# A change to a kernel

A Trainium2 kernel in raw Bass. Each change is traced through the code before it is run; then its result is given, and at the end why.

## The inputs

From the reference program:

~~~python
D_MODEL = 1024
BATCH = 1
SEQ = 512
DEPTH = 2
N_MIXERS = 2
S5_GROUP = 16
S5_GROUPS = D_MODEL // S5_GROUP
S5_STATE = 64
N_HEADS = 16
HEAD_DIM = D_MODEL // N_HEADS
IDX_HEADS = 8
IDX_DIM = 64
TOPK_MAX = 256
Q_BLOCK = 128
ROPE_THETA = 10000.0
D_FF = ((8 * D_MODEL // 3 + 255) // 256) * 256
N_S5 = (DEPTH + 1) // 2
N_DSA = DEPTH // 2
DSA_PROJ = 3 * D_MODEL + IDX_HEADS * IDX_DIM + IDX_DIM + IDX_HEADS
EPS = 1e-6
DEPTH_2 = 1
ATT_HEADS = 8
ATT_HEAD_DIM = 64
ATT_WIDTH = ATT_HEADS * ATT_HEAD_DIM
ATT_PATTERNS = ((128, 1), (512, 4), (2048, 16))
ATT_BLOCK = 128
SSD_HEADS = 8
SSD_HEAD_DIM = 64
SSD_WIDTH = SSD_HEADS * SSD_HEAD_DIM
SSD_GROUPS = 2
SSD_STATE = 128
SSD_CHUNK = 128
SSD_CONV_CH = SSD_WIDTH + 2 * SSD_GROUPS * SSD_STATE
DT_MIN = 0.001
DT_MAX = 0.1
LRU_WIDTH = 512
LRU_BLOCKS = 8
LRU_BLOCK_W = LRU_WIDTH // LRU_BLOCKS
LRU_C = 8.0
CONV_WIDTH = 4
D_MIX = ATT_WIDTH + SSD_WIDTH + LRU_WIDTH
NORM_EPS = 1e-6
SSD_NORM_EPS = 1e-5
def setup_inputs(seed=0):
    out = dict(first_inputs(seed))
    for name, value in second_inputs(seed + 1).items():
        if name != "x":
            out[name + "_2"] = value
    return out
def setup_inputs(seed=0):
    import zlib
    import numpy as np
    out = dict(_drawn_inputs(seed))
    spreads = {}
    factors = {'s5_lambda_re': 52.363,
     'dsa_q_norm': 8.0,
     'dsa_k_norm': 8.0,
     'ssd_conv_b_2': 5.132,
     'ssd_d_2': 4.4,
     'ssd_norm_2': 2.91,
     'lru_ba_2': 64.0,
     'lru_bx_2': 57.412,
     'lru_conv_b_2': 3.732,
     'norm_ffn_2': 3.263}
    for name, (base, spread) in spreads.items():
        noise = np.random.default_rng([zlib.crc32(name.encode()), seed]).standard_normal(out[name].shape)
        drawn = base * np.exp(spread * noise) if base else spread * noise
        out[name] = jnp.asarray(drawn.astype(out[name].dtype))
    for name, factor in factors.items():
        out[name] = (out[name] * factor).astype(out[name].dtype)
    return out
~~~

## The kernel

This version passes the check below. Parts that the changes do not touch are left out, as marked.

~~~python
import math
from contextlib import ExitStack
from itertools import count
import numpy as np
import concourse.bass as bass
from concourse import mybir
F32 = mybir.dt.float32
F32R = mybir.dt.float32r
ALU = mybir.AluOpType
ACT = mybir.ActivationFunctionType
AX_X = mybir.AxisListType.X
P = 128
D = 1024
T = 512
KT = D // P
TB = T // P
# ... lines 17 to 21 left out
NH, HD, IH = 16, 64, 8
TOPK = 128
SSD_EPS = 1e-5
AH, SH, SG, SN = 8, 8, 2, 128
XT, LT, CW = 8, 4, 4
# ... lines 27 to 30 left out
NC = T // CH
# ... lines 32 to 38 left out
R = 4
LOOK = 3
# ... lines 41 to 68 left out
def dilated_bias():
# ... lines 70 to 73 left out
    bias = -slopes[:, None, None] * dist + np.log(np.maximum(count, 1))
# ... lines 75 to 81 left out
PHASES = {"glu": 2 * KT, "gu0": 2 * FT, "down0": FT, "dsa": 4 * 7 + 1, "wo": KT, "gu1": 2 * FT, "down1": FT,
          "mix": 33, "out": 12, "gu2": 2 * FT, "down2": FT}
FIRST = dict(zip(PHASES, np.cumsum([0, *PHASES.values()]).tolist()))
N_UNITS = sum(PHASES.values())
def build(nc, d, out):
    ctx = ExitStack()
    with ctx:
        def sem(name):
            return ctx.enter_context(nc.semaphore(name))
        base = (nc.sbuf_base + 63) // 64 * 64
        end = nc.sbuf_usable_end
        def at(name, shape, offset, dt=F32):
            return nc.alloc_sbuf_tensor_at(name, [P, *shape], dt, offset=offset)
        KB = 1024
        RAW, HI, LO = base, base + 16 * KB, base + 32 * KB
        X = base + 48 * KB
        CST = X + 16 * KB
        SCR = CST + 4 * KB
        HT = SCR + 12 * KB
        BIGR = HT + 32 * KB
# ... lines 102 to 118 left out
        ps = ctx.enter_context(nc.psum_tensor("ps", [P, 8, T], F32))
        def const(name):
            return cst[:, CONST_AT[name]:CONST_AT[name] + CONST_WIDTH[name]]
        ident, ones, eps = const("ident"), const("ones"), const("eps")
        raw_landed = [sem(f"raw_landed{s}") for s in range(R)]
        hi_ready = sem("w_hi_ready")
        lo_ready = sem("w_lo_ready")
        unit_used = sem("unit_used")
        consts_landed = sem("consts_landed")
        def after(s, before=0):
            return lambda n: (s, n + before)
        def unit(k, it=None, per=R):
# ... lines 131 to 133 left out
        def load_units(sp, phase, view, after_head=None):
            n0, n = FIRST[phase], PHASES[phase]
            head = n % R if n0 else R
            def load(k, src, it=None):
                slot, number, _ = unit(k, it)
                if it is not None or k >= R:
                    sp.wait_ge(lo_ready, number - (R - 1))
                sp.dma_start(raw[slot][:], src).then_inc(raw_landed[slot], 16)
            for u in range(head):
                load(n0 + u, view[u])
            if after_head:
                after_head(sp)
            if n - head:
                with sp.Fori(0, (n - head) // R) as it:
                    for u in range(R):
                        load(n0 + head + u, view[bass.ds(it * R + (head + u), 1)].rearrange("a p n -> p (a n)"), it)
            assert (n - head) % R == 0
        def split_hi(act, k, it=None, per=R):
            if it is None and k >= N_UNITS:
                return
            slot, number, use = unit(k, it, per)
            act.wait_ge(raw_landed[slot], use * 16)
# ... lines 156 to 171 stand in the diff
            pe.matmul(o, wh, al, start=False, stop=False)
            return pe.matmul(o, wl, ah, start=False, stop=stop)
        def root_reciprocal(dve, out, m, t):
            dve.reciprocal(out, out)
# ... lines 176 to 187 left out
        braw = at("s5_b", [2, G * GH], RING + 1 * KB)
        craw = at("s5_c", [2, G * GH], RING + 9 * KB)
        bbar = at("s5_bbar", [2, G * GH], RING + 17 * KB)
        NT9 = (CH + 1) * G * 4
        pw = [at(f"s5_pw{n}", [CH + 1, G], RING + 25 * KB + NT9 * n) for n in range(7)]
        turn, pw_re, pw_im, pw_ims, pw_re2, pw_imn, wave = pw
# ... lines 194 to 228 left out
        S = {n: sem("s5_" + n) for n in (
# ... lines 230 to 233 left out
        toep_landed = [sem(f"s5_toep_landed{n}") for n in range(2)]
# ... lines 235 to 240 left out
        def s5_sync(sp):
# ... lines 242 to 249 left out
            def shift_taps(e, p, use):
                sp.wait_ge(S["conv_ready"], e + 1)
                sp.wait_ge(S["y_done"], e * 2 + 2)
# ... lines 253 to 267 left out
        def s5_gpsimd(pool):
# ... lines 269 to 299 left out
            def states_out(e, p):
                gs = bass.ds(e * QG, QG)
                pool.wait_ge(S["y_done"], e * 2 + 2)
# ... lines 303 to 321 left out
        def s5_scalar(act):
# ... lines 323 to 328 left out
            act.activation(small[:, 0, :], log_dt, ACT.Exp).then_inc(S["dt"], 1)
            act.wait_ge(S["turn"], 1)
# ... lines 331 to 347 left out
            act.activation(rstd5[:], sumsq[:], ACT.Sqrt, bias=eps, scale=1.0 / D).then_inc(S["std"], 1)
            act.drain().then_inc(S["prologue"], 1)
            def angles(e, p):
# ... lines 351 to 357 left out
                act.activation(cos_t[p][:], cos_t[p][:], ACT.Copy, scale=-2.0, bias=1.0).then_inc(S["half_ready"], 1)
# ... lines 359 to 361 left out
                act.wait_ge(S["y_done"], e * 2 + 2)
                act.activation(u_q[p][:], xs[:, bass.ds(e * QG, QG), :], ACT.Copy).then_inc(S["u_copied"], 1)
            def gelu(e, p):
# ... lines 365 to 369 left out
                act.activation(h_hi[:, bass.ds(e, 1), :], t32[p][:].unsqueeze(1), ACT.Copy).then_inc(S["yhi_ready"], 1)
# ... lines 371 to 384 left out
            def outputs(e):
                act.wait_ge(S["yT_ready"], e + 1)
                for b in range(QG // 4):
                    act.wait_ge(S["y_done"], e * 2 + (b + 5))
# ... lines 389 to 410 left out
        def s5_vector(dve):
# ... lines 412 to 438 left out
            dve.tensor_scalar(turn[:], turn[:], 0.5, -0.5, ALU.min, ALU.max).then_inc(S["turn"], 1)
# ... lines 440 to 452 left out
            a1, den, t0, t1, qr, qi, t2, t3 = (small[:, n, :] for n in range(5, 13))
# ... lines 454 to 505 left out
            def low(e, p):
                dve.wait_ge(S["yhi_ready"], e + 1)
                at_ = bass.ds(e, 1)
                dve.tensor_tensor(h_lo[:, at_, :], t32[p][:].unsqueeze(1), h_hi[:, at_, :].bitcast(F32), ALU.subtract)\
                    .then_inc(S["ylo_ready"], 1)
            def recurrence(e, p):
                dve.wait_ge(S["half_ready"], e + 3)
                dve.wait_ge(S["w_ready"], e + 3)
                n1 = NC - 1
# ... lines 515 to 517 left out
                dve.tensor_tensor(ztmp[:, :, 1:NC], wsw[:, :, 0:n1], sin_t[p][:, :, 1:NC], ALU.mult).then_inc(S["w_free"], 1)
# ... lines 519 to 525 left out
                dve.wait_ge(S["y_done"], e * 2 + 2)
# ... lines 527 to 553 left out
        def s5_tensor(pe):
# ... lines 555 to 585 left out
            def outputs(e, p, use, between=None):
# ... lines 587 to 598 left out
                for g in range(QG):
                    last = pe.matmul(out_of(g), zout[p][:, g, :], wout[p][:, g, :, :], start=False, stop=g % 4 == 3)
                    if g % 4 == 3:
                        last.then_inc(S["y_done"], 1)
# ... lines 603 to 625 left out
        class Gated:
            scaled = sem("gate_scaled")
            gate_done = sem("gate_done")
            pair_done = sem("pair_done")
            part_hi = sem("part_hi")
            out_ready = sem("pair_ready")
# ... lines 632 to 667 left out
        def ffn_scalar(act, ph):
            with act.Fori(0, ph.pairs // 2) as it:
                for jj in range(2):
# ... lines 671 to 673 left out
                    act.wait_ge(ph.scaled, it * 2 + (ph.before - KT + jj + 1))
# ... lines 675 to 678 left out
        def ffn_vector(dve, ph):
            with dve.Fori(0, ph.pairs // 2) as it:
                for jj in range(2):
                    k = FIRST[ph.name] + 2 * jj
                    dve.wait_ge(unit_used, done(unit(k, it)[1]))
                    dve.tensor_tensor(sq[jj][:], ps[:, 2 * jj, :], spread[:], ALU.mult).then_inc(ph.scaled, 1)
# ... lines 685 to 691 left out
                    dve.tensor_tensor(hid_lo[:, at_, :], t32[jj][:].unsqueeze(1), hid_hi[:, at_, :].bitcast(F32),
                                      ALU.subtract).then_inc(ph.out_ready, 1)
# ... lines 694 to 720 left out
        class Rows:
            tile_done = sem("rows_tile_done")
            x_ready = sem("rows_x_ready")
            sq_ready = sem("rows_sq_ready")
            acc_ready = sem("rows_acc_ready")
# ... lines 726 to 729 left out
        LAST = 2
        def rows_tensor(pe, ph, banks):
            n0, n = FIRST[ph.name], ph.k_tiles
            def products(k, kt, o, it=None, start=False, stop=False):
                slot = k % R
                cols = slice(o * P, (o + 1) * P)
                if it is None:
                    ah, al = ph.src_hi[:, kt, :], ph.src_lo[:, kt, :]
                else:
                    one = bass.ds(it * R + kt, 1)
                    ah, al = (s[:, one, :].rearrange("p a t -> p (a t)") for s in (ph.src_hi, ph.src_lo))
                return mm3(pe, ps[:, o, :], w_hi[slot][:, cols], w_lo[slot][:, cols], ah, al, start, stop)
            def whole(kt, it=None):
                _, number, _ = unit(n0 + kt, it)
                pe.wait_ge(lo_ready, number + 1)
                pe.wait_ge(*ph.in_ready((kt if it is None else it * R + kt) + 1))
                for o, wait in banks if kt == 0 and it is None else [(o, None) for o in range(KT)]:
                    if wait is not None:
                        pe.wait_ge(*wait)
                    last = products(n0 + kt, kt, o, it, start=(kt == 0 and it is None))
                last.then_inc(unit_used, 1)
            head = (n - R) % R or R
            for kt in range(head):
                whole(kt)
            if n - R > head:
                with pe.Fori(0, (n - R - head) // R) as it:
                    for kt in range(R):
                        whole(head + kt, it)
            for kt in range(n - R, n - LAST):
                whole(kt)
            pe.wait_ge(lo_ready, n0 + n)
            pe.wait_ge(*ph.in_ready(n))
            for o in range(KT):
                for kt in range(n - LAST, n):
                    last = products(n0 + kt, kt, o, stop=(kt == n - 1))
                last.then_inc(ph.tile_done, 1)
            pe.drain().then_inc(unit_used, LAST)
        def rows_scalar(act, ph, nm=None):
            n0, n = FIRST[ph.name], ph.k_tiles
# ... lines 769 to 817 left out
        class Norm:
            sum_ready = sem("norm_sum_ready")
            mean_ready = sem("norm_mean_ready")
            std_ready = sem("norm_std_ready")
            rstd_ready = sem("norm_rstd_ready")
            rstd_spread = sem("norm_spread")
            hi_done = sem("norm_hi_done")
            h_ready = sem("norm_h_ready")
# ... lines 826 to 850 left out
        def norm_high(act, nm, o):
            act.activation(h_hi[:, o, :], xT[:, o, :], ACT.Copy, scale=gain_of(nm, o)).then_inc(nm.hi_done, 1)
        def norm_low(dve, nm, o):
            dve.wait_ge(nm.hi_done, nm.before + o + 1)
            dve.scalar_tensor_tensor(h_lo[:, o, :], xT[:, o, :], gain_of(nm, o), h_hi[:, o, :].bitcast(F32), ALU.mult, ALU.subtract)\
                .then_inc(nm.h_ready, 1)
        def glu_norm_scalar(act, nm, ph):
            act.wait_ge(unit_used, done(FIRST[ph.name] + PHASES[ph.name] - 1))
            for o in range(KT):
                act.wait_ge(ph.pair_done, ph.before + o + 3)
                norm_high(act, nm, o)
# ... lines 862 to 877 stand in the diff
                self.p_ready = sem(name + "_p_ready")
# ... lines 879 to 1004 stand in the diff
            o6[0] += -(-4 * int(np.prod(shape)) // 32) * 32
            assert o6[0] <= end, name
            return at(name, shape, off)
        qT = dsabuf("qT", [KT, T])
        kT = dsabuf("kT", [KT, T])
        val = dsabuf("val", [TB, D])
        raw_off = o6[0]
        rawp = [dsabuf(f"rawp{n}", [TB, GROUP]) for n in range(2)]
        rope_off = o6[0]
        rope_a = dsabuf("rope_a", [2, GROUP])
        rope_b = dsabuf("rope_b", [2, GROUP])
        qi_off = o6[0]
        qiT = dsabuf("qiT", [IH // 2, T])
        kiT = dsabuf("kiT", [T])
        kin = dsabuf("kin", [TB, 2 * HD])
# ... lines 1020 to 1025 stand in the diff
        nmax = dsabuf("nmax", [TB * NH])
        den = dsabuf("den", [TB * NH])
# ... lines 1028 to 1035 stand in the diff
            "par_landed", "raw_ready", "sums_ready", "std_ready", "roped", "tr_ready", "tr_evac", "rem_copied", "wi_scale", "rem_turned", "rem_ready",
            "ki_ready", "val_ready", "idx_ready", "relu_ready", "relu_used")}
        att1 = Attention("att1", NH, qT, kT, val,
                         lambda tb, h: const("causal") if tb == 0 else score[tb][:, 0:(tb + 1) * P], pr, pt, nmax, den, h_hi, h_lo)
# ... lines 1040 to 1044 left out
        RAWBUF = {g: n % 2 for n, g in enumerate(ROT)}
        n_dsa = FIRST["dsa"] if "dsa" in FIRST else 0
        def end_of(g):
            return n_dsa + UNIT_OF[g] + (0 if g == REM else 3)
        def project_narrow(pe, w0, width, copied, buf):
            slot, number, _ = unit(w0)
            pe.wait_ge(lo_ready, number + 1)
            for kt in range(KT):
                cols = slice(kt * P, kt * P + width)
# ... lines 1054 to 1081 left out
        def dsa_tensor(pe, nm):
# ... lines 1083 to 1107 left out
            for n in range(3 * IH):
                tb, h = 1 + n // IH, n % IH
                rows = slice(HD * (h % 2), HD * (h % 2 + 1))
                keys = (tb + 1) * P
# ... lines 1112 to 1117 left out
            for g, last, before in ((K0, Q1, Q0), (K1, K0, Q1), (V0, K1, K0)):
                pe.wait_ge(A["raw_ready"], ROT.index(before) + 1)
                if before != Q0:
                    pe.wait_ge(A["tr_evac"], 5 + 4 * (ROT.index(before) - 1))
                def turn_before():
                    pe.wait_ge(A["raw_ready"], ROT.index(last) + 1)
                    transposes(before)
                proj(g, aside=turn_before)
            pe.wait_ge(A["raw_ready"], ROT.index(K1) + 1)
            pe.wait_ge(A["tr_evac"], 5 + 4 * ROT.index(K0))
# ... lines 1128 to 1131 left out
            pe.wait_ge(A["tr_evac"], 5 + 4 * ROT.index(K1))
            attn_tensor(pe, att1, banks_free=(A["val_ready"], 2))
        def dsa_scalar(act, nm):
# ... lines 1135 to 1154 left out
            def tr_out(g):
                n = ROT.index(g)
                first = 4 * n + (1 if n else 0)
                for c in range(4):
                    act.wait_ge(A["tr_ready"], first + c + 1)
                    o = {QI: qiT[:, c, :], Q0: qT[:, c, :], Q1: qT[:, 4 + c, :], K0: kT[:, c, :], K1: kT[:, 4 + c, :]}[g]
                    act.activation(o, ps[:, 4 * HALF_T[g] + c, :], ACT.Copy).then_inc(A["tr_evac"], 1)
# ... lines 1162 to 1170 left out
            act.activation(relu[1][0:HD + IH, :], ps[0:HD + IH, 4, :], ACT.Copy).then_inc(A["rem_copied"], 1)
# ... lines 1172 to 1184 left out
            act.activation(kiT[:], ps[:, 4, :], ACT.Copy).then_inc(A["tr_evac"], 1)
            for n in range(3 * IH):
                tb = 1 + n // IH
                keys = (tb + 1) * P
# ... lines 1189 to 1191 left out
                act.activation(relu[n % 2][:, 0:keys], ps[:, 4 + n % 2, 0:keys], ACT.Relu).then_inc(A["relu_ready"], 1)
# ... lines 1193 to 1201 left out
            for half, g in ((0, V0), (1, V1)):
# ... lines 1203 to 1207 left out
                for tb in range(TB):
                    last = act.activation(val[:, tb, half * GROUP:(half + 1) * GROUP], ps[:, 4 * HALF[g] + tb, :], ACT.Copy,
                                          scale=factor(tb))
                last.then_inc(A["val_ready"], 1)
            attn_scalar(act, att1)
        def dsa_vector(dve, nm):
# ... lines 1214 to 1238 left out
            def head_sums(g):
                dve.wait_ge(A["raw_ready"], ROT.index(g) + 1)
# ... lines 1241 to 1243 left out
            def head_norm(g):
                dve.wait_ge(A["std_ready"], ROT.index(g))
# ... lines 1246 to 1272 left out
            for n in range(3 * IH):
                tb, h = 1 + n // IH, n % IH
                keys = (tb + 1) * P
# ... lines 1276 to 1281 left out
            def select(rounds):
                def one():
                    for tb in range(1, TB):
                        dve.max(top8[:, tb - 1, :], score[tb][:, 0:(tb + 1) * P])
                    dve.drain()
                    for tb in range(1, TB):
                        s = score[tb][:, 0:(tb + 1) * P]
                        dve.match_replace(s, top8[:, tb - 1, :], s, TAKEN)
                    dve.drain()
# ... lines 1291 to 1309 left out
            attn_vector(dve, att1)
        o7 = [BIGR]
        def mixbuf(name, shape, dt=F32):
            off = o7[0]
            o7[0] += -(-4 * int(np.prod(shape)) // 32) * 32
            assert o7[0] <= end, name
            return at(name, shape, off, dt)
        v2 = mixbuf("v2", [TB, GROUP])
        conv_off = o7[0]
        convT = mixbuf("convT", [XT + LT, T])
        gqk_off = o7[0]
        gqkT = mixbuf("gqkT", [12, T])
# ... lines 1322 to 1327 stand in the diff
        lvec = mixbuf("lvec", [3, LT])
        svec = mixbuf("svec", [3, SH])
        sp8 = mixbuf("sp8", [6, LT])
        factors = mixbuf("factors", [T])
# ... lines 1332 to 1334 left out
        nmax2, den2 = mixbuf("nmax2", [TB * AH]), mixbuf("den2", [TB * AH])
        lmat_off = o7[0]
        lmat = mixbuf("lmat", [SH, P])
        r4, i4 = at("r4", [LT, T], bias_off), at("i4", [LT, T], bias_off + 8 * KB)
        a4 = at("a4", [LT, T], SCR)
        asq = [at(f"asq{n}", [T], SCR + 8 * KB + 2 * KB * n) for n in range(2)]
        H2 = HT + 24 * KB
        xdt, xdec, ysk0, ysk1, prev, junk = (at(n, [GROUP], SCR + 2 * KB * m)
                                             for m, n in enumerate(("xdt", "xdec", "ysk0", "ysk1", "prev", "junk")))
        ysk = [ysk0, ysk1]
# ... lines 1345 to 1352 stand in the diff
        gT = gqkT[:, 0:LT, :]
        dt_cols = gqkT[:, 0, :]
        q2T, k2T = gqkT[:, 4:8, :], gqkT[:, 8:12, :]
        M = {n: sem("mix_" + n) for n in (
            "par_landed", "bias_landed", "factors", "scaled", "tap_ready", "conv_done", "silu_ready", "copied", "gelu_ready", "z_ready", "v_ready",
# ... lines 1358 to 1360 left out
            "y_std", "y_done", "yT_ready", "l_hi")}
        att2 = Attention("att2", AH, q2T, k2T, v2, lambda tb, h: abias[:, h, (TB - 1 - tb) * P:T], pr2, pt2, nmax2, den2, mix_hi, mix_lo)
        n_mix = FIRST["mix"]
# ... lines 1364 to 1383 left out
        def mix_tensor(pe, nm):
# ... lines 1385 to 1410 left out
            def gates_of(j0):
                pe.wait_ge(M["conv_done"], 4 + j0 + 2)
                for j in range(j0, j0 + 2):
                    for which in range(2):
                        if j >= 2:
                            pe.wait_ge(M["lru_gates"], 2 * (j - 2) + which + 1)
# ... lines 1417 to 1486 left out
                for h in range(SH):
                    last = pe.matmul(ps[:, 7, h * HD:(h + 1) * HD], lmat[:, h, :], xdt[:, h * HD:(h + 1) * HD], start=True, stop=True)
                last.then_inc(M["yd_ps"], 1)
            pe.wait_ge(M["y_ready"], TB)
# ... lines 1491 to 1499 stand in the diff
        def mix_scalar(act, nm):
            def tap(index, b, n):
                w = convw[:, index, :].rearrange("p a k -> p (a k)")
                act.wait_ge(M["scaled"], n)
                act.activation(convT[:, index, :].rearrange("p a t -> p (a t)"), t32[b % 2][:], ACT.Identity,
                               bias=w[:, CW:CW + 1], scale=w[:, CW - 1:CW]).then_inc(M["tap_ready"], 1)
            def split(u):
                split_hi(act, n_mix + u + LOOK)
# ... lines 1508 to 1514 left out
            act.activation(factors[:], ps[:, 7, :], ACT.Copy).then_inc(M["factors"], 1)
            for b in range(4):
                tap(bass.ds(XT + b, 1), b, b + 1)
            def sigmoids(j0):
                for j in range(j0, j0 + 2):
                    for which in range(2):
                        act.wait_ge(M["lru_ps"], 2 * j + which + 1)
                        act.activation((r4, i4)[which][:, j, :], ps[:, 4 + 2 * (j % 2) + which, :], ACT.Sigmoid,
                                       bias=lvec[:, which, j:j + 1]).then_inc(M["lru_gates"], 1)
# ... lines 1524 to 1531 left out
            act.activation(dt_cols[0:SH, :], ps[0:SH, 4, :], ACT.Copy).then_inc(M["dt_copied"], 1)
            act.wait_ge(M["lru_small"], 1)
            act.activation(sp8[:, 0, :], sp8[:, 0, :], ACT.Exp, scale=-1.0).then_inc(M["lru_e"], 1)
            act.activation(svec[:, 1, :], svec[:, 1, :], ACT.Exp).then_inc(M["lru_e"], 1)
# ... lines 1536 to 1539 left out
            act.activation(dts[:, 2, :], dts[:, 1, :], ACT.Exp, scale=-1.0).then_inc(M["dt_sum"], 1)
# ... lines 1541 to 1555 left out
            act.activation(tot[:], ps[:, 5, 0:TB * SH], ACT.Copy).then_inc(M["acs_out"], 1)
# ... lines 1557 to 1567 left out
            act.activation(dtdec[:], dtdec[:], ACT.Exp).then_inc(M["dec_out"], 1)
# ... lines 1569 to 1576 left out
            def group_roots(c):
                act.wait_ge(M["y_ready"], c + 1)
                if c:
                    act.wait_ge(M["y_done"], c)
# ... lines 1581 to 1583 left out
                act.activation(gstd[:], gsum[:], ACT.Sqrt, bias=const("eps_ssd"), scale=1.0 / 256).then_inc(M["y_std"], 1)
            for c in range(TB):
# ... lines 1586 to 1590 left out
                act.activation(btok[:], ps[:, 1, 0:SG * SN], ACT.Copy).then_inc(M["b_out"], 1)
                split(TILE0 + j + 1)
                act.wait_ge(M["seg_ready"], c + 1)
                act.activation(lmat[:], lmat[:], ACT.Exp).then_inc(M["L_exp"], 1)
# ... lines 1595 to 1602 left out
            for m in range(4):
                act.wait_ge(M["yT_ready"], m + 1)
                act.activation(mix_hi[:, 4 + m, :], ps[:, 4 + m, :], ACT.Copy).then_inc(M["l_hi"], 1)
            for j in range(LT):
                act.activation(mix_hi[:, 8 + j, :], xT3[:, j, :], ACT.Copy).then_inc(M["l_hi"], 1)
        def mix_vector(dve, nm):
# ... lines 1609 to 1611 left out
            def taps(index, bank, n, number):
# ... lines 1613 to 1616 left out
                dve.tensor_tensor(x[:], ps[:, bank, :], factors[:], ALU.mult).then_inc(M["scaled"], 1)
# ... lines 1618 to 1669 left out
            dve.tensor_tensor(dtdec[:], tot[:], acs[:], ALU.subtract).then_inc(M["dec_in"], 1)
# ... lines 1671 to 1678 left out
            def heads(ap):
# ... lines 1680 to 1686 left out
            def group_norm(c):
# ... lines 1688 to 1695 left out
                last.then_inc(M["y_done"], 1)
# ... lines 1697 to 1699 left out
            for c in range(TB):
# ... lines 1701 to 1708 left out
                dve.tensor_tensor(heads(ysk[c % 2][:]), x, bc(svec[:, 2, :], 2, HD), ALU.mult).then_inc(M["x_out"], 1)
# ... lines 1710 to 1720 left out
                if c:
                    dve.wait_ge(M["yo_ps"], c)
                    dve.tensor_tensor(heads(xdec[:]), heads(ps[:, 1, :]), bc(eacs[:, hs], 2, HD), ALU.mult).then_inc(M["yo_out"], 1)
# ... lines 1724 to 1741 left out
            for m in range(8):
                dve.wait_ge(M["l_hi"], m + 1)
                src = ps[:, 4 + m, :] if m < 4 else xT3[:, m - 4, :]
                dve.tensor_tensor(mix_lo[:, 4 + m, :], src, mix_hi[:, 4 + m, :].bitcast(F32), ALU.subtract).then_inc(mix_in, 1)
# ... lines 1746 to 1751 left out
        mix_in = sem("mix_parts")
        norms, rows = count(), count()
# ... lines 1754 to 1769 left out
        wo = rows_of("wo", KT, h_hi, h_lo, att1.tiles_ready, hi_early=KT - LAST, lo_early=KT - LAST)
# ... lines 1771 to 1779 left out
        out_ready, out_landed = sem("out_ready"), sem("out_landed")
        def after_pairs(ph):
            n = ph.before + ph.pairs
            return [(o, None) for o in range(4, 7)] + [(0, (ph.pair_done, n + 1)), (1, None), (2, (ph.pair_done, n + 2)), (3, None), (7, None)]
        block = ctx.enter_context(nc.Block())
        @block.sync
        def _(sp):
# ... lines 1787 to 1791 left out
            load_units(sp, "wo", d["w_o"])
# ... lines 1793 to 1799 left out
                sp.wait_ge(out_ready, o + 1)
                sp.dma_start(out[:, o, :], xT[:, o, :]).then_inc(out_landed, 16)
            sp.wait_ge(out_landed, 16 * KT)
# ... lines 1803 to 1809 stand in the diff
            glu_scalar(act, glu)
            glu_norm_scalar(act, norm_f0, glu)
            norm_root(act, norm_f0)
# ... lines 1813 to 1818 left out
            rows_scalar(act, wo, norm_f1)
# ... lines 1820 to 1832 left out
        def _(dve):
# ... lines 1834 to 1845 left out
            rows_vector(dve, wo, norm_f1)
# ... lines 1847 to 1855 left out
        @block.tensor
        def _(pe):
            pe.sem_inc(unit_used, 1)
            s5_tensor(pe)
            gated_tensor(pe, glu)
# ... lines 1861 to 1867 stand in the diff
            rows_tensor(pe, w_out, [(o, None) for o in range(4)] + [(o, (mix_in, o - 3)) for o in range(4, KT)])
            gated_tensor(pe, gu2, norm_f2, (w_out.x_ready, w_out.before + 2))
            rows_tensor(pe, down2, after_pairs(gu2))
            norm_sums(pe, norm_end)
            norm_spread(pe, norm_end)
def kernel(**inputs):
    import concourse.bacc as bacc
    from concourse.bass_utils import run_bass_kernel_spmd
    i = {k: np.asarray(v) for k, v in inputs.items()}
# ... lines 1877 to 1880 left out
    def pairs(gate, value):
# ... lines 1882 to 1951 left out
~~~

## The check

Each version is built for the chip and then run in the instruction-level simulator with its race detector on. The run must end, and the outputs must be finite and agree with the reference within bounds. A version can fail by a data race, a semaphore race, a deadlock, NaN or inf, wrong values, a read of memory that it has not written, or a refusal by the build. The simulator fills memory that was never written with NaN and refuses most reads of bytes that still belong to an earlier tile. The race detector takes semaphore waits and drains, with what follows from them, as order. Queue order serves between TensorE's matmuls and transposes, except in the row-tile case below; on another engine it does not order a compute instruction's write after an earlier compute instruction's read, whatever the distance. It also counts as data races, when nothing orders them, two engines on one PSUM bank and 32-partition quadrant, reads included; two matmuls from different row tiles of one tiling mode into one bank and quadrant; and two Pool instructions in which different Q7 cores both read or both write the same 16 partitions, the cores being counted from each operand's start partition. A wait on an engine's compute instruction covers its earlier compute instructions. Most reads of SBUF or PSUM bytes last written under another tensor's name are refused, padding included.

## Change 1, to the kernel above

~~~diff
--- before.py
+++ after.py
@@ -156,16 +156,16 @@
             if it is not None or k >= R:
                 act.wait_ge(unit_used, number - (R - 2))
             act.activation(w_hi[slot][:], raw[slot][:], ACT.Copy).then_inc(hi_ready, 1)
-        def split_lo_all(pool):
+        def split_lo(pool, n0, n1):
             def one(k, it=None):
                 slot, number, _ = unit(k, it)
                 pool.wait_ge(hi_ready, number + 1)
                 pool.tensor_tensor(w_lo[slot][:], raw[slot][:], w_hi[slot][:].bitcast(F32), ALU.subtract)\
                     .then_inc(lo_ready, 1)
-            with pool.Fori(0, N_UNITS // R) as it:
+            with pool.Fori(0, (n1 - n0) // R) as it:
                 for k in range(R):
-                    one(k, it)
-            for k in range(N_UNITS // R * R, N_UNITS):
+                    one(n0 + k, it)
+            for k in range(n0 + (n1 - n0) // R * R, n1):
                 one(k)
         def mm3(pe, o, wh, wl, ah, al, start, stop):
             pe.matmul(o, wh, ah, start=start, stop=False)
@@ -862,16 +862,28 @@
         def glu_norm_vector(dve, nm):
             for o in range(KT):
                 norm_low(dve, nm, o)
-        BLOCKS = [3, 2, 0, 1]
         P_AT = {3: 0, 2: 4 * P, 0: 7 * P, 1: 8 * P}
-        L_AT = {3: (0, 0), 2: (1, 0), 0: (1, 3 * P), 1: (2, 0)}
-        T_AT = {0: (3, 0), 1: (4, 0), 3: (4, 3 * P), 2: (5, 0)}
-        PT_AT = {kb: (bank - 3) * T + c for kb, (bank, c) in T_AT.items()}
         N_P = P * TB * (TB + 1) // 2
-        PR_BUFS, PT_BUFS = 3, 2
+        PR_BUFS, PIECES = 6, 5
+        LOGITS = [(0, 3), (1, 3), (0, 2), (1, 2), (0, 1), (1, 0), (1, 1), (0, 0)]
+        L_AT = {(0, 3): (0, 0), (1, 3): (1, 0), (0, 2): (2, 0), (0, 0): (2, 3 * P), (1, 2): (3, 0), (1, 0): (3, 3 * P),
+                (0, 1): (4, 0), (1, 1): (4, 2 * P)}
+        MASKS = [(0, 3), (1, 3), (1, 2), (1, 0), (0, 2), (0, 0), (0, 1), (1, 1)]
+        NTH_MASK = {which: n + 1 for n, which in enumerate(MASKS)}
+        BANK_FULL = {bank: max(n + 1 for n, which in enumerate(LOGITS) if L_AT[which][0] == bank) for bank in range(5)}
+        BANK_READ = {bank: max(NTH_MASK[which] for which in LOGITS if L_AT[which][0] == bank) for bank in range(5)}
+        TURNED = [[(0, 0, tb) for tb in range(4)],
+                  [(0, 1, 1), (0, 1, 2), (0, 1, 3), (0, 3, 3)],
+                  [(0, 2, 2), (0, 2, 3), (1, 2, 2), (1, 2, 3)],
+                  [(1, 0, tb) for tb in range(4)],
+                  [(1, 1, 1), (1, 1, 2), (1, 1, 3), (1, 3, 3)]]
+        PT_AT = {(0, 0): (0, 0), (0, 1): (1, 0), (0, 3): (1, 3 * P), (0, 2): (2, 0), (1, 2): (2, 2 * P),
+                 (1, 0): (3, 0), (1, 1): (4, 0), (1, 3): (4, 3 * P)}
+        PV_BANK, T_BANK = 5, 6
         class Attention:
             def __init__(self, name, heads, qT, kT, val, mask, pr, pt, nmax, den, hi, lo):
                 self.heads, self.qT, self.kT, self.val, self.mask = heads, qT, kT, val, mask
+                self.pairs = heads // 2
                 self.pr, self.pt, self.nmax, self.den, self.hi, self.lo = pr, pt, nmax, den, hi, lo
                 self.L_ready = sem(name + "_L_ready")
                 self.masked = sem(name + "_masked")
@@ -879,126 +891,166 @@
                 self.r_ready = sem(name + "_r_ready")
                 self.scaled = sem(name + "_scaled")
                 self.pT_ready = sem(name + "_pT_ready")
-                self.pt_out = sem(name + "_pt_out")
+                self.pt_dve = sem(name + "_pt_dve")
+                self.pt_act = sem(name + "_pt_act")
                 self.pv_done = sem(name + "_pv_done")
                 self.o_hi = sem(name + "_o_hi")
                 self.o_done = sem(name + "_o_done")
             def tiles_ready(self, n):
-                return self.o_done, 2 * n
+                return self.o_done, n
+            def piece_out(self, j, k):
+                return (self.pt_act, 2 * j + k // 2 + 1) if k % 2 else (self.pt_dve, 3 * j + k // 2 + 1)
+            def probs(self, j, s):
+                return self.pr[(2 * j + s) % PR_BUFS]
         def attn_tensor(pe, a, banks_free=None):
-            def logits(h):
-                rows = slice(HD * (h % 2), HD * (h % 2 + 1))
-                for k, tb in enumerate(BLOCKS):
-                    bank, c = L_AT[tb]
-                    if h and tb != 0:
-                        pe.wait_ge(a.masked, TB * (h - 1) + {3: 1, 2: 3, 1: 4}[tb])
+            def logits(j, these):
+                for n in these:
+                    s, tb = LOGITS[n]
+                    rows = slice(HD * s, HD * (s + 1))
+                    bank, c = L_AT[s, tb]
+                    if j:
+                        pe.wait_ge(a.masked, 8 * (j - 1) + BANK_READ[bank])
+                    if (s, tb) == (1, 1):
+                        pe.wait_ge(a.L_ready, 8 * j + LOGITS.index((0, 1)) + 1)
                     keys = (tb + 1) * P
-                    last = pe.matmul(ps[:, bank, c:c + keys], a.qT[rows, h // 2, tb * P:(tb + 1) * P], a.kT[rows, h // 2, 0:keys],
-                                     start=True, stop=True)
-                    if tb != 2:
-                        last.then_inc(a.L_ready, 1)
-            def turn(h):
-                pe.wait_ge(a.scaled, h + 1)
-                for bank, kbs in ((3, (0,)), (4, (1, 3)), (5, (2,))):
-                    if h:
-                        pe.wait_ge(a.pt_out, 3 * (h - 1) + bank - 2)
-                    for kb in kbs:
-                        for tb in range(kb, TB):
-                            c = T_AT[kb][1] + (tb - kb) * P
-                            p = P_AT[tb] + kb * P
-                            last = pe.transpose(ps[:, bank, c:c + P], a.pr[h % PR_BUFS][:, p:p + P], ident)
-                    last.then_inc(a.pT_ready, 1)
-            def values(h):
-                pe.wait_ge(a.pt_out, 3 * (h + 1))
-                if h >= 2:
-                    pe.wait_ge(a.o_done, h - 1)
-                for kb in range(TB):
-                    n = T - kb * P
-                    last = pe.matmul(ps[:, 6 + h % 2, kb * P:T], a.val[:, kb, (h // 2) * P:(h // 2 + 1) * P],
-                                     a.pt[h % PT_BUFS][:, PT_AT[kb]:PT_AT[kb] + n], start=(kb == 0), stop=(kb == TB - 1))
+                    pe.matmul(ps[:, bank, c:c + keys], a.qT[rows, j, tb * P:(tb + 1) * P], a.kT[rows, j, 0:keys],
+                              start=True, stop=True).then_inc(a.L_ready, 1)
+            def turn(j, k):
+                n = PIECES * j + k
+                if n >= 2:
+                    pe.wait_ge(*a.piece_out((n - 2) // PIECES, (n - 2) % PIECES))
+                for m, (s, kb, tb) in enumerate(TURNED[k]):
+                    p = P_AT[tb] + kb * P
+                    last = pe.transpose(ps[:, T_BANK + n % 2, m * P:(m + 1) * P], a.probs(j, s)[:, p:p + P], ident)
+                last.then_inc(a.pT_ready, 1)
+            def values(j):
+                def product(s, kb, start, stop):
+                    k, c = PT_AT[s, kb]
+                    n, h = T - kb * P, 2 * j + s
+                    return pe.matmul(ps[HD * s:HD * (s + 1), PV_BANK, kb * P:T], a.val[:, kb, h * HD:(h + 1) * HD],
+                                     a.pt[k][:, c:c + n], start=start, stop=stop)
+                pe.wait_ge(*a.piece_out(j, 2))
+                pe.wait_ge(*a.piece_out(j, 3))
+                if j:
+                    pe.wait_ge(a.o_done, j)
+                for kb in (0, 2):
+                    for s in range(2):
+                        product(s, kb, kb == 0, False)
+                pe.wait_ge(*a.piece_out(j, 4))
+                for kb in (1, 3):
+                    for s in range(2):
+                        last = product(s, kb, False, kb == 3)
                 last.then_inc(a.pv_done, 1)
-            logits(0)
-            logits(1)
+            logits(0, range(4))
             if banks_free is not None:
                 pe.wait_ge(*banks_free)
+            logits(0, range(4, 8))
+            logits(1, range(8))
+            for j in range(a.pairs):
+                more = j + 2 < a.pairs
+                pe.wait_ge(a.scaled, TB * (2 * j + 1))
+                turn(j, 0)
+                turn(j, 1)
+                if more:
+                    logits(j + 2, (0, 1))
+                pe.wait_ge(a.scaled, TB * (2 * j + 2))
+                turn(j, 2)
+                if more:
+                    logits(j + 2, (2, 3))
+                turn(j, 3)
+                if more:
+                    logits(j + 2, (4, 5))
+                turn(j, 4)
+                if more:
+                    logits(j + 2, (6, 7))
+                values(j)
+        def attn_scalar(act, a):
+            def exps(j, s, blocks):
+                h = 2 * j + s
+                for tb in blocks:
+                    act.wait_ge(a.masked, 8 * j + NTH_MASK[s, tb])
+                    p, n = a.probs(j, s)[:, P_AT[tb]:P_AT[tb] + (tb + 1) * P], h * TB + tb
+                    last = act.activation(p, p, ACT.Exp, bias=a.nmax[:, n:n + 1], scale=-1.0, accum_out=a.den[:, n:n + 1])
+                return last
+            def turned_out(j, k):
+                if j and k == 1:
+                    act.wait_ge(a.pv_done, j)
+                n = PIECES * j + k
+                act.wait_ge(a.pT_ready, n + 1)
+                act.activation(a.pt[k][:], ps[:, T_BANK + n % 2, :], ACT.Copy).then_inc(a.pt_act, 1)
+            def high(j):
+                act.wait_ge(a.pv_done, j + 1)
+                act.activation(a.hi[:, j, :], ps[:, PV_BANK, :], ACT.Copy).then_inc(a.o_hi, 1)
+            for s in range(2):
+                exps(0, s, (3, 2, 1, 0)).then_inc(a.p_ready, 1)
+            for j in range(a.pairs):
+                more = j + 1 < a.pairs
+                if j:
+                    high(j - 1)
+                turned_out(j, 1)
+                if more:
+                    exps(j + 1, 0, (3, 2))
+                turned_out(j, 3)
+                if more:
+                    exps(j + 1, 0, (1, 0)).then_inc(a.p_ready, 1)
+                    exps(j + 1, 1, (3, 2, 1, 0)).then_inc(a.p_ready, 1)
+            high(a.pairs - 1)
+        def attn_gpsimd(pool, a):
             for h in range(a.heads):
-                turn(h)
-                if h + 2 < a.heads:
-                    logits(h + 2)
-                if h:
-                    values(h - 1)
-            values(a.heads - 1)
-        def attn_scalar(act, a):
-            def block(tb):
-                return slice(P_AT[tb], P_AT[tb] + (tb + 1) * P)
-            def exps(h):
-                for k, tb in enumerate(BLOCKS):
-                    act.wait_ge(a.masked, TB * h + k + 1)
-                    p, n = a.pr[h % PR_BUFS][:, block(tb)], h * TB + tb
-                    last = act.activation(p, p, ACT.Exp, bias=a.nmax[:, n:n + 1], scale=-1.0, accum_out=a.den[:, n:n + 1])
-                last.then_inc(a.p_ready, 1)
-            def scale(h):
-                act.wait_ge(a.r_ready, h + 1)
-                for tb in BLOCKS:
-                    p, n = a.pr[h % PR_BUFS][:, block(tb)], h * TB + tb
-                    last = act.activation(p, p, ACT.Copy, scale=a.den[:, n:n + 1])
-                last.then_inc(a.scaled, 1)
-            def high(h):
-                act.wait_ge(a.pv_done, h + 1)
-                rows = slice(HD * (h % 2), HD * (h % 2 + 1))
-                act.activation(a.hi[rows, h // 2, :], ps[rows, 6 + h % 2, :], ACT.Copy).then_inc(a.o_hi, 1)
-            exps(0)
-            scale(0)
-            exps(1)
-            for h in range(a.heads):
-                if h + 1 < a.heads:
-                    scale(h + 1)
-                if h >= 2:
-                    high(h - 2)
-                if h + 2 < a.heads:
-                    exps(h + 2)
-            high(a.heads - 2)
-            high(a.heads - 1)
+                pool.wait_ge(a.r_ready, h + 1)
+                for tb in (3, 2, 1, 0):
+                    p, n = a.pr[h % PR_BUFS][:, P_AT[tb]:P_AT[tb] + (tb + 1) * P], h * TB + tb
+                    pool.tensor_scalar(p, p, a.den[:, n:n + 1], None, ALU.mult).then_inc(a.scaled, 1)
         def attn_vector(dve, a):
-            def masks(h):
-                if h >= PR_BUFS:
-                    dve.wait_ge(a.pT_ready, 3 * (h - PR_BUFS + 1))
-                for tb in BLOCKS:
-                    bank, c = L_AT[tb]
+            def masks(j, these):
+                for i in these:
+                    s, tb = MASKS[i]
+                    if i < 2 and 2 * j + s >= PR_BUFS:
+                        dve.wait_ge(a.pT_ready, PIECES * (j - PR_BUFS // 2 + 1))
+                    bank, c = L_AT[s, tb]
+                    h = 2 * j + s
                     keys, n = (tb + 1) * P, h * TB + tb
-                    dve.wait_ge(a.L_ready, 3 * h + bank + 1)
-                    dve.tensor_tensor_reduce(out=a.pr[h % PR_BUFS][:, P_AT[tb]:P_AT[tb] + keys], in0=ps[:, bank, c:c + keys],
+                    dve.wait_ge(a.L_ready, 8 * j + BANK_FULL[bank])
+                    dve.tensor_tensor_reduce(out=a.probs(j, s)[:, P_AT[tb]:P_AT[tb] + keys], in0=ps[:, bank, c:c + keys],
                                              in1=a.mask(tb, h), scale=-(HD ** -0.5), scalar=3e38, op0=ALU.add, op1=ALU.min,
                                              accum_out=a.nmax[:, n:n + 1]).then_inc(a.masked, 1)
-            def reciprocals(h):
+            def reciprocals(j, s):
+                h = 2 * j + s
                 dve.wait_ge(a.p_ready, h + 1)
                 r = a.den[:, h * TB:(h + 1) * TB]
                 dve.reciprocal(r, r).then_inc(a.r_ready, 1)
-            def turned_out(h):
-                if h >= PT_BUFS:
-                    dve.wait_ge(a.pv_done, h - PT_BUFS + 1)
-                for k in range(3):
-                    n = T if k < 2 else N_P - 2 * T
-                    dve.wait_ge(a.pT_ready, 3 * h + k + 1)
-                    dve.tensor_copy(a.pt[h % PT_BUFS][:, k * T:k * T + n], ps[:, 3 + k, 0:n]).then_inc(a.pt_out, 1)
-            def low(h):
-                dve.wait_ge(a.o_hi, h + 1)
-                rows = slice(HD * (h % 2), HD * (h % 2 + 1))
-                dve.tensor_tensor(a.lo[rows, h // 2, :], ps[rows, 6 + h % 2, :], a.hi[rows, h // 2, :].bitcast(F32), ALU.subtract)\
-                    .then_inc(a.o_done, 1)
-            masks(0)
-            reciprocals(0)
-            masks(1)
-            for h in range(a.heads):
-                if h + 1 < a.heads:
-                    reciprocals(h + 1)
-                turned_out(h)
-                if h + 2 < a.heads:
-                    masks(h + 2)
-                if h >= 2:
-                    low(h - 2)
-            low(a.heads - 2)
-            low(a.heads - 1)
+            def turned_out(j, k):
+                if j and k == 0:
+                    dve.wait_ge(a.pv_done, j)
+                n = PIECES * j + k
+                dve.wait_ge(a.pT_ready, n + 1)
+                dve.tensor_copy(a.pt[k][:], ps[:, T_BANK + n % 2, :]).then_inc(a.pt_dve, 1)
+            def low(j):
+                dve.wait_ge(a.o_hi, j + 1)
+                dve.tensor_tensor(a.lo[:, j, :], ps[:, PV_BANK, :], a.hi[:, j, :].bitcast(F32), ALU.subtract).then_inc(a.o_done, 1)
+            masks(0, range(8))
+            masks(1, range(4))
+            reciprocals(0, 0)
+            masks(1, range(4, 8))
+            reciprocals(0, 1)
+            for j in range(a.pairs):
+                more, next_ = j + 2 < a.pairs, j + 1 < a.pairs
+                turned_out(j, 0)
+                if j:
+                    low(j - 1)
+                if more:
+                    masks(j + 2, (0, 1))
+                turned_out(j, 2)
+                if more:
+                    masks(j + 2, (2, 3))
+                if next_:
+                    reciprocals(j + 1, 0)
+                turned_out(j, 4)
+                if more:
+                    masks(j + 2, (4, 5, 6, 7))
+                if next_:
+                    reciprocals(j + 1, 1)
+            low(a.pairs - 1)
         o6 = [BIGR]
         def dsabuf(name, shape, parts=P):
             off = o6[0]
@@ -1020,6 +1072,7 @@
         rope = dsabuf("rope", [2, TB, HD])
         hgain = dsabuf("hgain", [2, HD])
         rtab = dsabuf("rtab", [2, 2, TB, HD])
+        wi_off = o6[0]
         wi = dsabuf("wi", [TB, IH])
         hsum, hstd, htmp = (dsabuf(n, [TB * 8]) for n in ("hsum", "hstd", "htmp"))
         kisum, kistd, kitmp = (dsabuf(n, [TB]) for n in ("kisum", "kistd", "kitmp"))
@@ -1028,8 +1081,8 @@
         top8 = dsabuf("top8", [3, 8])
         hsq = at("hsq", [TB, GROUP], rope_off)
         pr = [at(f"pr{n}", [N_P], raw_off + 4 * N_P * n) for n in range(PR_BUFS)]
-        pt = [at(f"pt{n}", [N_P], raw_off + 4 * N_P * (PR_BUFS + n)) for n in range(PT_BUFS)]
-        assert raw_off + 4 * N_P * (PR_BUFS + PT_BUFS) <= qi_off + 8 * KB
+        pt = [at(f"pt{n}", [T], raw_off + 4 * N_P * PR_BUFS + 2 * KB * n) for n in range(PIECES)]
+        assert raw_off + 4 * N_P * PR_BUFS + 2 * KB * PIECES <= wi_off
         score = [None] + [at(f"score{n}", [T], SCR + 2 * KB * (1 + n)) for n in range(3)]
         relu = [at(f"relu{n}", [T], SCR + 8 * KB + 2 * KB * n) for n in range(2)]
         A = {n: sem("dsa_" + n) for n in (
@@ -1322,6 +1375,7 @@
         z2 = mixbuf("z2", [TB, GROUP])
         bias_off = o7[0]
         abias = mixbuf("abias", [AH, T])
+        gates_off = o7[0]
         gates = mixbuf("gates", [LT, 2, P])
         normw = mixbuf("normw", [GROUP])
         convw = mixbuf("convw", [XT + LT, CW + 1])
@@ -1345,8 +1399,10 @@
         btok_off = o7[0]
         btok = mixbuf("btok", [SG * SN])
         assert btok_off == lmat_off + 4 * KB
-        pr2 = [at(f"pr2_{n}", [N_P], o) for n, o in enumerate((SCR, SCR + 4 * N_P, H2))]
-        pt2 = [at(f"pt2_{n}", [N_P], o) for n, o in enumerate((gqk_off, lmat_off))]
+        bc_off = conv_off + 8 * KB
+        pr2 = [at(f"pr2_{n}", [N_P], o) for n, o in enumerate((SCR, SCR + 4 * N_P, H2, bc_off, gqk_off, gates_off))]
+        pt2 = [at(f"pt2_{n}", [T], o)
+               for n, o in enumerate((lmat_off, lmat_off + 2 * KB, H2 + 4 * N_P, bc_off + 4 * N_P, gqk_off + 4 * N_P))]
         mix_hi = at("mix_hi", [12, T], HT, F32R)
         mix_lo = at("mix_lo", [12, T], conv_off, F32R)
         xT3 = convT[:, XT:XT + LT, :]
@@ -1491,9 +1547,10 @@
             pe.wait_ge(M["copied"], PER_CHUNK * TB)
             pe.wait_ge(M["lru_done"], 1)
             attn_tensor(pe, att2)
-            pe.wait_ge(att2.o_done, AH)
+            pe.wait_ge(M["y_done"], TB)
             for m in range(4):
-                pe.wait_ge(M["y_done"], TB)
+                if 4 + m == PV_BANK:
+                    pe.wait_ge(att2.o_done, AH // 2)
                 for c in range(TB):
                     last = pe.transpose(ps[:, 4 + m, c * P:(c + 1) * P], z2[:, c, m * P:(m + 1) * P], ident)
                 last.then_inc(M["yT_ready"], 1)
@@ -1803,7 +1860,11 @@
         @block.gpsimd
         def _(pool):
             s5_gpsimd(pool)
-            split_lo_all(pool)
+            split_lo(pool, 0, FIRST["wo"] + LOOK)
+            attn_gpsimd(pool, att1)
+            split_lo(pool, FIRST["wo"] + LOOK, FIRST["out"] + LOOK)
+            attn_gpsimd(pool, att2)
+            split_lo(pool, FIRST["out"] + LOOK, N_UNITS)
         @block.scalar
         def _(act):
             s5_scalar(act)
@@ -1861,7 +1922,7 @@
             gated_tensor(pe, gu0, norm_f0)
             rows_tensor(pe, down0, after_pairs(gu0))
             dsa_tensor(pe, norm_m1)
-            rows_tensor(pe, wo, [(o, None) for o in range(6)] + [(o, (att1.o_done, NH - 7 + o)) for o in (6, 7)])
+            rows_tensor(pe, wo, [(o, None) for o in range(KT) if o != PV_BANK] + [(PV_BANK, (att1.o_done, NH // 2))])
             gated_tensor(pe, gu1, norm_f1, (wo.x_ready, wo.before + 2))
             rows_tensor(pe, down1, after_pairs(gu1))
             mix_tensor(pe, norm_m2)
~~~

### Trace

1. The hunks, in order.
- `split_lo(pool, n0, n1)`: the Pool split is cut into ranges; `hi_ready`, `lo_ready`, `w_lo`.
- Tables: `PR_BUFS` 6, `PIECES` 5; logits in banks 0 to 4, `PV_BANK` 5, transposes in banks 6 and 7.
- `Attention`: `pt_dve`, `pt_act` replace `pt_out`; `o_done` counts pairs.
- `attn_tensor`: two heads per trip; logits from rows 0:64 and 64:128; values into two partition halves of bank 5.
- `attn_scalar`: `scale` removed; copies pieces 1 and 3.
- `attn_gpsimd`: new, scales `pr` in place, `scaled` +4 per head.
- `attn_vector`: new mask order; copies pieces 0, 2, 4.
- `wi_off`; `pr`, `pt` grow from `raw_off`.
- `gates_off`, `bc_off`; six `pr2`, five `pt2`.
- `mix_tensor` tail: `o_done` awaited only for bank 5.
- Pool block: splits interleaved with attention.
- `wo`: bank 5 last, behind `(att1.o_done, 8)`.

2. Do two row tiles meet in one logits bank? The Trainium skill, "PSUM — Partial Sum Buffer", states that different row tiles may not write one bank at the same time. `L_AT` gives bank 0 (0,3); bank 1 (1,3); bank 2 (0,2),(0,0); bank 3 (1,2),(1,0); bank 4 (0,1),(1,1). Only bank 4 mixes s=0 and s=1. (0,1) is index 4, so `pe.wait_ge(a.L_ready, 8 * j + 5)` precedes (1,1) and orders them. Next pair: (0,1) of j waits `masked >= 8(j-1)+8`, whose mask waited `L_ready >= 8(j-1)+7`, covering (1,1) at index 6. Both directions are ordered.

3. Mask reads against logits writes. `BANK_FULL` = {0:1, 1:2, 2:8, 3:6, 4:7}; `BANK_READ` = {0:1, 1:2, 2:6, 3:4, 4:8}. Each mask waits for the last matmul in its bank; each overwrite waits for the bank's last mask of the previous pair. Columns fit: 384+128 and 256+256 give 512.

4. Transpose banks. `turn(j,k)` writes bank 6+n%2 after `piece_out` of n-2. For n=5 (j=1,k=0): piece (0,3), `pt_act >= 2`. n=6: (0,4), `pt_dve >= 3`. n=39: (7,2), `pt_dve >= 23`. The copier waits `pT_ready >= n+1`; one reader per bank at a time. `TURNED[2]` needs both heads and follows `scaled >= 4(2j+2)`. Layouts match `PT_AT`: kb=1 takes 384 columns of piece 1, kb=3 column 384; piece 2 holds 256 each.

5. Values. Both halves start with kb=0 over columns 0:512 on partitions 0:64 and 64:128, different quadrants, so the two `start=True` do not clear each other. Waits: `pt_dve >= 3j+2` covers pieces 0 and 2, `pt_act >= 2j+2` covers 1 and 3, then piece 4. `o_done >= j` follows `low(j-1)`, which follows `high(j-1)`. Rewrites of `pt` wait `pv_done >= j` at the first copy on each engine. Bank 5 has one user at a time.

6. Progress of the loop. PE trip j: `turn(j,2)` needs head 2j+1 scaled, from `reciprocals(j,1)` at the end of DVE trip j-1. `logits(j+2,(0,1))` needs masks 0,1 of pair j+1, done in DVE trip j-1. DVE `masks(j+2,(2,3))` needs `L_ready >= 8(j+2)+6`, issued before `turn(j,4)`, after `turn(j,3)`, which needs ACT piece (j,1); ACT reaches it after `high(j-1)`. `reciprocals(j+1,0)` needs ACT exps after piece (j,3). `logits(j+2,(6,7))` needs nothing of `turned_out(j,4)`. No cycle appears. Prologue: DVE `reciprocals(0,0)` follows `masks(1, range(4))`, needing logits index 5 of pair 1, which waits only on masks of pair 0.

7. Reuse of `pr`. Pair j=3 rewrites pr0, pr1 after `pT_ready >= 5`, all transposes of pair 0, of which pieces 2, 3 and 4 followed `scaled >= 8`. Pair 7 waits for 25, pair 4. Correct.

8. Pool ranges. FIRST: glu 0, gu0 16, down0 60, dsa 82, wo 111 with FT=22 (D_FF 2816); gu1 119, down1 163, mix 185, out 218; N_UNITS 296. Ranges 0..114, 114..221, 221..296. `one(n0 + k, it)` starts at 114; `load_units` also passes offset k with `it`, and the body of `unit` is left out. Pool needs units 111 to 113 high-split before ACT enters attention; `rows_scalar` and `dsa_scalar` lines with `LOOK` are left out. Unit 113 waits `unit_used >= 111`; PE's opening `sem_inc` and 111 finished units before attention give 112. Satisfiable.

9. Pool legality. Operands `pr` and `den` are SBUF, all from partition 0, in place; each core keeps its own partitions, and the four blocks of a head are disjoint columns. The Trainium skill, "GPSIMD Engine Reference", warns of reads across cores between consecutive Pool instructions; none occurs. `r_ready >= h+1` follows `p_ready`, so exps are complete. Neighbouring split instructions touch `w_lo`, `raw`, `w_hi` only. Whether the check counts one `den` scalar column as shared turns on equal start partitions, which hold. `scaled` has Pool as sole incrementer, shared between no attentions.

10. Space of att1. 6×5120 + 5×2048 = 40960 bytes. Up to `wi_off`: rawp 16384, rope_a/b 8192, qiT 8192, kiT 2048, kin 2048, rope 2048, hgain 512, rtab 4096 = 43520. The assert holds. `pr5` (25600 to 30720) covers part of qiT; `pt` covers the end of qiT, kiT, kin, rope, hgain, part of rtab. First `pt` writes follow `pT_ready`, after PE waited `tr_evac` for K1, hence after all rotation; qiT and kiT readers are earlier PE matmuls.

11. Early banks of att1. Formerly logits used banks 0 to 2 before `banks_free`; now indices 0 to 3 use banks 0, 1, 2, 3 before it. If V1 sits in banks 4 to 7, bank 3 belongs to the same half as 0 to 2, freed by `tr_evac` or `val_ready` on ACT; `HALF` is left out. Banks 4 to 7 follow `val_ready >= 2`.

12. Aliases of att2. `bc_off` covers convT tiles 4 to 7 (8 KiB: 5120+2048 fits), the B and C tiles; `gqk_off` covers gT; `gates` is 4096 bytes plus normw 2048, so `pr2_5` (5120) overwrites the first 1024 bytes of `normw`. `group_norm` reads `normw` on DVE; its last call sits in left-out lines 1724 to 1741. `pr2_5` is first written by `masks(2, (0,1))` on DVE. In the passing code `pr2_1` at SCR+5120 already covers `ysk0`, `ysk1`, and the tail waits `y_done >= TB` after attention. If the last `group_norm` precedes attention, its read of `normw` must be covered by a wait chain: `y_done` is not awaited by PE before `attn_tensor`; only ACT's `group_roots` waits `y_done >= c`, up to 3. The read in `group_norm(3)` is then followed on DVE by increments `masked`, which PE awaits, and `L_ready >= 16+2` returns to DVE; a wait on a later DVE instruction covers the earlier, so the write is ordered. If it follows attention, the read would find `pr2_5` bytes; those lines are not printed.

13. Tail of mix. Bank 4 transposes follow the last logits' readers? Masks of pair 3 precede `scaled`, which PE awaited. Banks 6, 7: pieces 3 and 4 awaited in `values(3)`. Bank 5 waits `o_done >= 4`. `mix_lo` tiles 4 to 7 overlay `pr2_3`, `pt2_3`, written after `l_hi`, after all PE reads. `mix_hi` ends at HT+24 KiB = H2. For `wo`, kt=0 needs `o_done >= 1`; banks 0 to 4, 6, 7 are free by the same chains, bank 5 by `o_done >= 8`.

14. Weighing. No printed line shows a fault. The riskiest new accesses are the two row tiles in bank 4, closed by `pe.wait_ge(a.L_ready, 8 * j + LOGITS.index((0, 1)) + 1)`, and `pr2_5` over `normw`, whose last reader is unprinted. The forecast is a pass, with moderate confidence.

Verdict before the run: it passes the check (chance of passing: 57 in 100).

### Result

The version passed the check. It also gave the right result on a Trainium2 chip.

## Why change 1 passed

A near version failed with a data race:

~~~text
PsumBankConflict: PSUM bank conflict (core 0): PE WRITE(ps) and the earlier PE WRITE(ps) both use PSUM bank 4, partitions 0-31, and nothing orders them: the earlier instruction is PE instruction #3249 and engine PE is only synchronized with PE instructions through #3244. PSUM collision: two Tensor Engine matmuls from different row tiles (stationary operands at SBUF partitions 0 and 64, tiling mode 64x128) write the same PSUM bank quadrant (partitions 0-127 and 0-127) without ordering. The PE array runs different row tiles of one tiling mode concurrently; on trn2 this is NRT error 1004 (PSUM_COLLISION) at 4 or more fp32 columns per matmul and silently wrong sums at 1-2 columns.
[cut]
~~~

From that version to this one:

~~~diff
--- before.py
+++ after.py
@@ -911,4 +911,6 @@
                     if j:
                         pe.wait_ge(a.masked, 8 * (j - 1) + BANK_READ[bank])
+                    if (s, tb) == (1, 1):
+                        pe.wait_ge(a.L_ready, 8 * j + LOGITS.index((0, 1)) + 1)
                     keys = (tb + 1) * P
                     pe.matmul(ps[:, bank, c:c + keys], a.qT[rows, j, tb * P:(tb + 1) * P], a.kT[rows, j, 0:keys],
~~~

The place most exposed is bank 4 of the logits. `L_AT` puts `(0, 1)` at columns 0:256 and `(1, 1)` at 256:512 of that bank, and `rows = slice(HD * s, HD * (s + 1))` gives their stationary operands start partitions 0 and 64, two row tiles. No other logits bank mixes the two values of `s`.

The deciding rule stands in the message and in the Trainium skill, "PSUM — Partial Sum Buffer", which agree: different row tiles of one tiling mode may not write one bank and quadrant at once, disjoint columns or not, and queue order does not separate them.

`pe.wait_ge(a.L_ready, 8 * j + LOGITS.index((0, 1)) + 1)`, value 8j+5, holds `(1, 1)` until `(0, 1)` has completed. The near version lacks it, and its message names bank 4 and partitions 0 and 64; #3249 is likely the `(0, 1)` matmul. That version on a chip: not run.

The opposite direction is closed by `a.masked >= 8 * (j - 1) + 8`, whose mask waited for `L_ready` 8(j-1)+7. Before the change each head's logits matmuls shared one row tile, and the `a.masked` waits separated successive heads in a bank.

The trace in hindsight. Step 2 decided the case: it singled out bank 4, computed 8j+5 and closed both directions, and step 14 named the two row tiles in bank 4 as one of the two riskiest accesses. Steps 8 (the body of `unit`, the `LOOK` splits), 10 (`GROUP` taken as 512), 11 (`HALF`) and 12 (where `normw` is last read) rested on left-out lines. The pass settles these for the check: the Pool ranges progress, the assert up to `wi_off` holds, bank 3 is free before `banks_free`, and `normw` is not read after `pr2_5` overwrites it. The near version's fault is the one step 2 tested.

To carry over. When a change packs matmul outputs of two heads into shared PSUM banks, list for each bank the start partitions of the stationary operands. Wherever they differ within one bank and quadrant and the two matmuls are of one tiling mode, look between the two matmuls for a semaphore wait that holds the later one until the earlier one has completed, or for an explicit drain, both within a trip and from one trip to the next.
